# A change to a kernel

A Trainium2 kernel in Tile. Each change is traced through the code before it is run; then its result is given, and at the end why.

## The inputs

From the reference program:

~~~python
D_MODEL = 1024
BATCH = 1
SEQ = 1024
DEPTH = 1
DEC_BATCH = 8
DEC_SEQ = 8
PAST_LEN = 4096
PAGE_SIZE = 128
N_HEADS = 8
N_KV_HEADS = 2
HEAD_DIM = 64
GQA_GROUP = N_HEADS // N_KV_HEADS
IDX_HEADS = 8
IDX_DIM = 64
TOPK_MAX = 256
Q_BLOCK = 128
GLA_HEADS = 4
GLA_DK_TOT = D_MODEL // 2
GLA_DV_TOT = D_MODEL
GLA_DK = GLA_DK_TOT // GLA_HEADS
GLA_DV = GLA_DV_TOT // GLA_HEADS
GATE_RANK = 16
GATE_TAU = 16.0
GLA_CHUNK = 64
D_FF = 4 * D_MODEL
NORM_EPS = 1e-5
DN_ALPHA = (2 * DEPTH) ** 0.25
DN_BETA = (8 * DEPTH) ** -0.25
PROJ_SPLITS = (
    ('q_a', N_HEADS * HEAD_DIM),
    ('k_a', N_KV_HEADS * HEAD_DIM),
    ('v_a', N_KV_HEADS * HEAD_DIM),
    ('q_i', IDX_HEADS * IDX_DIM),
    ('k_i', IDX_DIM),
    ('w_i', IDX_HEADS),
    ('q_b', GLA_DK_TOT),
    ('k_b', GLA_DK_TOT),
    ('v_b', GLA_DV_TOT),
    ('g_b', GLA_DV_TOT),
    ('a_b', GATE_RANK),
    ('gate_a', D_MODEL),
    ('gate_b', D_MODEL),
)
kernel_name = 'dsa_gla_gated_hybrid_step'
def setup_inputs(seed: int = 0) -> dict:
    key = jax.random.key(seed)
    ks = jax.random.split(key, 24)
    f32 = jnp.float32
    n_pages = PAST_LEN // PAGE_SIZE
    used = DEC_BATCH * n_pages
    n_pool = used + max(1, used // 4)
    def nrm(k, shape, scale):
        return jax.random.normal(k, shape, f32) * scale
    page_table = jax.random.permutation(ks[0], n_pool)[:used].reshape(DEC_BATCH, n_pages).astype(jnp.int32)
    return {
        'x_prompt': nrm(ks[1], (BATCH, SEQ, D_MODEL), 1.0),
        'x_sample': nrm(ks[2], (DEC_BATCH, DEC_SEQ, D_MODEL), 1.0),
        'cache_k': nrm(ks[3], (DEPTH, n_pool, PAGE_SIZE, N_KV_HEADS, HEAD_DIM), 1.0),
        'cache_v': nrm(ks[4], (DEPTH, n_pool, PAGE_SIZE, N_KV_HEADS, HEAD_DIM), 1.0),
        'cache_kidx': nrm(ks[5], (DEPTH, n_pool, PAGE_SIZE, IDX_DIM), 1.0),
        'state_gla': nrm(ks[6], (DEPTH, DEC_BATCH, GLA_HEADS, GLA_DK, GLA_DV), 0.5),
        'page_table': page_table,
        'w_in': nrm(ks[7], (DEPTH, D_MODEL, D_IN), D_MODEL ** -0.5),
        'w_alpha2': nrm(ks[8], (DEPTH, GATE_RANK, GLA_DK_TOT), GATE_RANK ** -0.5),
        'b_alpha': nrm(ks[9], (DEPTH, GLA_DK_TOT), 0.1),
        'gla_norm_g': 1.0 + nrm(ks[10], (DEPTH, GLA_DV), 0.02),
        'w_attn_o': nrm(ks[11], (DEPTH, N_HEADS * HEAD_DIM, D_MODEL), (N_HEADS * HEAD_DIM) ** -0.5),
        'w_gla_o': nrm(ks[12], (DEPTH, GLA_DV_TOT, D_MODEL), GLA_DV_TOT ** -0.5),
        'w_out': nrm(ks[13], (DEPTH, D_MODEL, D_MODEL), DN_BETA * D_MODEL ** -0.5),
        'ln1_g': 1.0 + nrm(ks[14], (DEPTH, D_MODEL), 0.02),
        'ln1_b': nrm(ks[15], (DEPTH, D_MODEL), 0.02),
        'w_ff1': nrm(ks[16], (DEPTH, D_MODEL, D_FF), D_MODEL ** -0.5),
        'w_ff2': nrm(ks[17], (DEPTH, D_FF, D_MODEL), DN_BETA * D_FF ** -0.5),
        'ln2_g': 1.0 + nrm(ks[18], (DEPTH, D_MODEL), 0.02),
        'ln2_b': nrm(ks[19], (DEPTH, D_MODEL), 0.02),
    }
def setup_inputs(seed=0):
    import zlib
    import numpy as np
    out = dict(_drawn_inputs(seed))
    spreads = {}
    factors = {'gla_norm_g': 25.03,
     'ln1_g': 2.757,
     'ln1_b': 2.762,
     'ln2_g': 8.436,
     'ln2_b': 8.232,
     'cache_k': 3.815,
     'cache_v': 2.992,
     'cache_kidx': 3.147}
    for name, (base, spread) in spreads.items():
        noise = np.random.default_rng([zlib.crc32(name.encode()), seed]).standard_normal(out[name].shape)
        drawn = base * np.exp(spread * noise) if base else spread * noise
        out[name] = __import__('jax').numpy.asarray(drawn.astype(out[name].dtype))
    for name, factor in factors.items():
        out[name] = (out[name] * factor).astype(out[name].dtype)
    return out
~~~

## The kernel

This version passes the check below. Parts that the changes do not touch are left out, as marked.

~~~python
from collections import deque
from contextlib import ExitStack
import numpy as np
import concourse.bacc as bacc
import concourse.bass as bass
import concourse.tile as tile
from concourse import bass_utils, mybir
from concourse._compat import with_exitstack
from concourse.masks import make_identity
F32 = mybir.dt.float32
F32R = mybir.dt.float32r
BF = mybir.dt.bfloat16
# ... lines 13 to 15 left out
OP = mybir.AluOpType
# ... lines 17 to 19 left out
P = 128
TP = 1024
TS = 64
T = TP + TS
KT = 8
NB = 8
PAST = 4096
KEYS = PAST + TS
HALF = 2048
SW = HALF + TS
# ... lines 30 to 35 stand in the diff
NPG = 34
QIS = 4
NPX = 8
NBP = 32
NBS = 6
NRW = 6
# ... lines 42 to 55 left out
NAHL = 4
# ... lines 57 to 78 left out
def f32(ap):
    return ap.bitcast(F32)
def view(ap, offset, dims):
    return bass.AP(tensor=ap.tensor, offset=ap.offset + offset, ap=[list(d) for d in dims])
class Counted(Exception):
    pass
class Clock:
# ... lines 86 to 93 left out
        self.after = {}
# ... lines 95 to 99 left out
    def take(self, tile, name, tag, bufs):
        k = (name, self.seen.get((name, None), 0))
# ... lines 102 to 105 left out
        if self.uses:
            free = self.free.setdefault(tag, [0.0] * bufs)
            self.left[n] = (self.uses.get(k, 0), tag)
# ... lines 109 to 111 left out
            else:
                t = self.t["pe"] + 3.0
                self.owed[tag] = self.owed.get(tag, 0) + 1
                self.short.append((tag, name))
            self.after[n] = t
        return tile
    def drop(self, n):
        k = self.key.get(n)
# ... lines 120 to 122 left out
        if n in self.left:
# ... lines 124 to 126 left out
            else:
                del self.left[n]
                if self.owed.get(tag, 0):
                    self.owed[tag] -= 1
                else:
                    self.free[tag].append(self.used[n])
    @staticmethod
    def span(ap):
# ... lines 135 to 138 left out
        lo = ap.offset % max(d[0][0], 1)
        return name, lo, lo + 1 + sum((c - 1) * abs(s) for s, c in list(d)[1:])
    def ready(self, ap):
        name, lo, hi = self.span(ap)
        return max((t for a, b, t in self.written.get(name, ()) if a < hi and b > lo), default=0.0)
    def bank(self, tile):
        name = tile.tensor.name
        self.psum.add(name)
        free = [i for i in range(8) if self.banks[i] is None or self.banks[i] not in self.pinned]
        i = min(free, key=lambda i: self.used.get(self.banks[i], 0.0))
        self.after[name] = self.used.get(self.banks[i], 0.0)
        self.banks[i] = name
    def cost(self, e, op, outs, ins):
# ... lines 152 to 157 left out
        if e == "dve":
            return 0.069 + n * {"reciprocal": 0.00625, "tensor_tensor_scan": 0.0021}.get(op, 0.00104) + 0.06 * (aps > 3)
# ... lines 160 to 177 left out
    def note(self, e, op, a, k):
        ap = [x for x in a if isinstance(x, bass.AP)]
        outs = [k[n] for n in ("out", "accum_out") if isinstance(k.get(n), bass.AP)]
        ins = [x for n, x in k.items() if n not in ("out", "accum_out") and isinstance(x, bass.AP)]
        if isinstance(k.get("out"), bass.AP):
# ... lines 183 to 189 left out
        start = max([self.t[e]] + [self.ready(x) for x in ins] + [self.after.get(x.tensor.name, 0.0) for x in outs])
        held = e in self.shared and self.locks(e, op, outs, ins)
        if held:
            for lo, hi in self.shared["pool" if e == "dve" else "dve"]:
                if lo <= start < hi:
                    start = hi
        if e == "act" and "dma" not in op:
            f = {AF.Ln: 1, AF.Sqrt: 2, AF.Exp: 0, AF.Tanh: 0}.get(a[2] if len(a) > 2 else k.get("func"), self.table)
# ... lines 198 to 201 left out
        if held:
            self.shared[e].append((start, end))
        if "dma" in op:
            x = outs[0]
            n = x.size() if callable(x.size) else x.size
            self.ring[e] = max(self.ring.get(e, 0.0), end + 0.6) + 4 * n / 360e3
            if e == "sp":
                self.fly.append(self.ring[e])
            end = self.ring[e] + DMAL
        lag = LAGS.get(e, LAG) + (POOLLAG * (end - start) if e == "pool" and "dma" not in op else 0.0)
        for x in ins + outs:
            name = x.tensor.name
            self.used[name] = max(self.used.get(name, 0.0), end + lag)
        for x in outs:
            name, lo, hi = self.span(x)
            w = [r for r in self.written.get(name, ()) if not (lo <= r[0] and r[1] <= hi)]
            self.written[name] = w + [(lo, hi, end + lag)]
        for x in ins + outs:
            self.drop(x.tensor.name)
class Engine:
    def __init__(self, clock, raw, name):
        self.clock, self.raw, self.name = clock, raw, name
    def __getattr__(self, op):
        f = getattr(self.raw, op)
# ... lines 226 to 230 left out
class Stream:
# ... lines 232 to 240 left out
    def step(self):
# ... lines 242 to 249 left out
        elif y:
            self.need = y
class Order:
# ... lines 253 to 255 left out
    def add(self, gen, engines=("dve", "act"), slack=2.0, margin=None, at=None):
# ... lines 257 to 259 left out
    def run(self, until):
        c = self.clock
        while not all(s.done for s in list(until)):
            now = c.t["pe"]
            best = None
            for s in self.streams:
                w = s.when()
                if w is None:
                    continue
# ... lines 269 to 280 left out
def hybrid_step(ctx, tc, A, O, uses):
# ... lines 282 to 284 left out
    pe, dve, act, pool, sp = eng
    psum = ctx.enter_context(tc.tile_pool(name="psum", bufs=8, space=PSUM))
    dram = ctx.enter_context(tc.tile_pool(name="dram", bufs=1, space=DRAM))
# ... lines 288 to 294 left out
    at_s = [dram.tile([512, 2, 384], F32R, name=f"at_s{c}") for c in range(3)]
    ga_s = [dram.tile([2, P, T], F32, name=f"ga_s{f}") for f in range(8)]
    mk_s = dram.tile([P, 2 * T], BF, name="mk_s")
    def bank(name, pin=False):
        t = psum.tile([P, 512], F32, name=name, tag="bank", bufs=8)
        clock.bank(t)
        if pin:
            clock.pinned.add(t.tensor.name)
        return t
# ... lines 304 to 307 left out
    def xpage(name, dt=F32, shape=(P, 2, 384)):
# ... lines 309 to 312 left out
    env = locals()
    with ExitStack() as ph:
        front(ph, tc, env, A, O)
    with ExitStack() as ph:
        back(ph, tc, env, A, O)
# ... lines 318 to 321 left out
def front(ph, tc, env, A, O):
    nc = tc.nc
    clock = env["clock"]
    pe, dve, act, pool, sp = env["eng"]
    bank, unpin, const, idf = env["bank"], env["unpin"], env["const"], env["idf"]
    qa_s, ka_s, va_s, ob_s, at_s, ga_s = (env[n] for n in ("qa_s", "ka_s", "va_s", "ob_s", "at_s", "ga_s"))
    pgs = ph.enter_context(tc.tile_pool(name="pgs", bufs=1))
    env["deep"] = 1 << 30
    env["alone"] = ()
    gpool = ph.enter_context(tc.tile_pool(name="csg", bufs=1))
    phase = ph.enter_context(ExitStack())
    cs = [phase.enter_context(tc.tile_pool(name="csa", bufs=1, reuse_waits="tile"))]
    order = Order(clock)
    def page(name, dt=F32, shape=None):
        return clock.take(pgs.tile(shape or [P, T], dt, name=name, tag="pg", bufs=NPG), name, "pg", NPG)
# ... lines 337 to 359 left out
    sp.dma_start(ptab, view(A["page_table"], 0, [[0, P], [32, 8], [1, 32]]))
# ... lines 361 to 364 left out
    def w_load(i):
        src, kt, m = jobs[i][0]
        pages = []
        for k0 in range(0, kt, 1024 // m):
            kn = min(1024 // m, kt - k0)
            r = page(f"wr{i}_{k0}", F32, [P, kn, m])
            sp.dma_start(r, src[:, k0:k0 + kn, :])
            pages.append([r, None, kn])
        wt[i] = pages
    def w_split(i):
        for n, e in enumerate(wt[i]):
# ... lines 376 to 382 left out
    def w_get(i):
        while state["split"] <= min(i + (i not in env["alone"]), len(jobs) - 1):
            while state["dma"] <= min(state["split"] + (1 if i < env["deep"] else 2), len(jobs) - 1):
# ... lines 386 to 403 left out
    for c, (c0, n) in enumerate(CH):
# ... lines 405 to 442 left out
    raw = {}
# ... lines 444 to 446 left out
        raw[n] = l = page(f"kir{qq}{p}", F32R, [P, 1024])
        sp.dma_start(f32(l.rearrange("p (g k) -> p g k", g=8)),
                     view(ci_s[p // 2], (p % 2 * 64 + qq * 16) * 8192, [[P, P], [16384, 8], [1, P]]))
    for c, (c0, n) in enumerate(CH):
# ... lines 451 to 525 left out
    def fmajor(w, c, name):
        c0, n = CH[c]
        ps = bank(name, True)
# ... lines 529 to 535 left out
    def to_stacks(ps, c, st):
        c0, n = CH[c]
# ... lines 538 to 545 left out
    def qi_job(f):
        def run(w):
            st = [page(f"qi{2 * f + e}", F32R) for e in range(2)]
# ... lines 549 to 554 left out
    def misc_job(w):
        for c in range(3):
            c0, n = CH[c]
# ... lines 558 to 575 left out
    def qa_job(f):
        def run(w):
            st = [page(f"qa{2 * f + e}", F32R) for e in range(2)]
# ... lines 579 to 629 left out
    def idx_sample():
# ... lines 631 to 668 left out
        def sums(p, r, n, po, first, last):
# ... lines 670 to 712 left out
    def ka_job(w):
        st = [page(f"ka{i}", F32R) for i in range(4)]
        for c in range(3):
            c0, n = CH[c]
# ... lines 717 to 736 left out
    def va_job(w):
        vf[0] = page("vf")
        for c in range(3):
            c0, n = CH[c]
# ... lines 741 to 743 left out
        order.add(va_tail(vf.pop(0)), at=0)
# ... lines 745 to 764 left out
        def __init__(self, name, tiles, sign=0):
# ... lines 766 to 831 left out
        for qt in (0, 1):
# ... lines 833 to 835 left out
    def top_sample():
# ... lines 837 to 857 left out
        lo, hi, nx = g.m, gt_, gc
        dve.tensor_scalar(hi, g.u, 31, -1, op0=OP.arith_shift_right, op1=OP.bitwise_xor)
        dve.scalar_tensor_tensor(g.u, hi, 0x7fffffff, g.u, op0=OP.bitwise_and, op1=OP.bitwise_xor)
        dve.tensor_scalar(lo, g.u, 0xffff, None, op0=OP.bitwise_and)
        dve.tensor_scalar(lo, lo, 1.0, None, op0=OP.add)
        dve.tensor_scalar(hi, lo, 16, None, op0=OP.arith_shift_right)
        dve.tensor_scalar(nx, g.u, 16, None, op0=OP.arith_shift_right)
        dve.tensor_tensor(hi, hi, nx, op=OP.add)
        dve.tensor_scalar(hi, hi, 16, None, op0=OP.logical_shift_left)
        dve.tensor_scalar(lo, lo, 0xffff, None, op0=OP.bitwise_and)
        dve.tensor_tensor(nx, hi, lo, op=OP.bitwise_or)
# ... lines 869 to 876 left out
        ps = pairs(prt[:, 0:2])
# ... lines 878 to 894 left out
        ps = pairs(prt[:, 0:2])
# ... lines 896 to 921 left out
        sp.dma_start(env["mk_s"][:, :SW], mk["s"][:, :SW])
    G = [dict() for _ in range(4)]
    def qkb_job(h, key, scale):
        def run(w):
            t = page(f"g{key}{h}")
            for c in range(3):
                c0, n = CH[c]
                ps = yield from fmajor(w, c, f"{key}b{h}_{c}")
                act.activation(t[:, c0:c0 + n], ps[:, :n], AF.Copy, scale=scale)
            G[h][key] = t
        return run
    def vb_job(h):
        def run(w):
            v = [page(f"gv{h}{i}", F32, [P, 4, 256]) for i in range(2)] + [csg(f"gvs{h % 2}", [P, 256])]
            for t0 in range(0, 9, 2):
                ps = bank("psv", True)
                for t in range(t0, min(t0 + 2, 9)):
                    m = P if t < 8 else TS
# ... lines 940 to 944 left out
                else:
                    act.activation(v[2][:TS], ps[:TS, :256], AF.Copy)
            G[h]["v"] = v
        return run
    def gla_pre(h):
# ... lines 950 to 953 left out
        for c in range(3):
            c0, n = CH[c]
            s = slice(c0, c0 + n)
# ... lines 957 to 986 left out
    def gla(h):
# ... lines 988 to 993 left out
        ps = bank("psas")
        pe.matmul(ps[:TS, :TS], k[:, TP:T], q[:, TP:T], start=True, stop=True)
        pe.transpose(ps[:TS, P:2 * P], k[:, TP:T], idf)
        ats = csg("ats", [TS, TS])
        dve.tensor_tensor(ats, ps[:TS, :TS], bde, op=OP.mult)
        kts = csg("kts", [TS, P])
        act.activation(kts, ps[:TS, P:2 * P], AF.Copy)
        qz = small("gqz", 512).rearrange("p (a b) -> p a b", b=TS)
        pool.tensor_tensor(qz, q[:, None, TP:T].to_broadcast([P, 8, TS]), bcol, op=OP.mult)
        st = {}
        def half(i):
            st[i] = page(f"gst{i}", F32, [P, 4, 256])
            sp.dma_start(st[i], A["state"][4 * i:4 * i + 4, h].rearrange("b k v -> k b v"))
        half(0)
        def sample():
            po = bank("pos", True)
            dve.memset(ssq[64:128, 8:9], 1.0)
            yield [ats, vs[:TS]]
            pe.matmul(po[:TS, :256], ats, vs[:TS], start=True, stop=False)
            for i in range(2):
                kz = small("gkz", 512).rearrange("p (a b) -> p a b", b=P)
                pool.tensor_tensor(kz[:TS], kts[:, None, :].to_broadcast([TS, 4, P]),
                                   brow[:, 4 * i:4 * i + 4, None].to_broadcast([TS, 4, P]), op=OP.mult)
                yield [st[i], qz]
                for b in range(4):
                    pe.matmul(po[:TS, :256], qz[:, 4 * i + b, :], st[i][:, b, :], start=False, stop=i == 1 and b == 3)
                if i == 0:
                    half(1)
                for j in range(2):
                    yield [kz]
                    pu = bank("pus")
                    for x in range(2):
                        pe.matmul(pu[:, x * 256:(x + 1) * 256], kz[:TS, 2 * j + x, :], vs[:TS], start=True, stop=True)
                    for x in range(2):
# ... lines 1028 to 1031 left out
                        dve.scalar_tensor_tensor(st[i][:, b, :], st[i][:, b, :], la, u, op0=OP.mult, op1=OP.add)
                sp.dma_start(O["gla_s"][4 * i:4 * i + 4, h].rearrange("b k v -> k b v"), st[i])
            unpin(po)
            yield [po]
            act.activation(vs[:TS], po[:TS, :256], AF.Square, accum_out=ssq[:TS, 8:9])
            act.activation(vs[:TS], po[:TS, :256], AF.Copy)
# ... lines 1038 to 1055 left out
        at, kt = yield from quads(0)
# ... lines 1057 to 1102 left out
        for ci in range(9):
            v = (va, vb)[ci // 4][:, ci % 4, :] if ci < 8 else vs[:TS]
            m = P if ci < 8 else TS
# ... lines 1106 to 1109 left out
    def g_job(h, j):
        def run(w):
# ... lines 1112 to 1114 left out
            for c in range(3):
                c0, n = CH[c]
# ... lines 1117 to 1120 left out
                for tt in range(c0 // P, (c0 + n + P - 1) // P):
                    x0 = tt * P - c0
                    if tt < 8:
                        pe.transpose(po[:, x0:x0 + P], o[tt // 4][:, tt % 4, js], idf)
                    else:
                        pe.transpose(po[:, x0:x0 + TS], o[2][:TS, js], idf[:TS, :TS])
                dve.scalar_tensor_tensor(t[:, :n], t[:, :n], 1.0, pg[:, :n], op0=OP.add, op1=OP.mult)
                dve.scalar_tensor_tensor(t[:, :n], po[:, :n], gn5[:, j:j + 1], t[:, :n], op0=OP.mult, op1=OP.mult)
                sp.dma_start(ob_s[2 * h + j][:, c0:c0 + n], t[:, :n])
        return run
    def gate_job(f, i):
        def run(w):
            t = page(f"gate{i}{f}")
            for c in range(3):
                c0, n = CH[c]
                ps = yield from fmajor(w, c, f"gate{i}{f}_{c}")
                act.activation(t[:, c0:c0 + n], ps[:, :n], AF.Tanh, scale=0.5)
            sp.dma_start(ga_s[f][i], t)
        return run
    units = [(qt, 2 * g + hp) for g in range(2) for qt in range(7, -1, -1) for hp in range(2)]
# ... lines 1141 to 1143 left out
    def loadq(i):
        if i < len(units):
            qt, hp = units[i]
            qs[i] = clock.take(cs[0].tile([P, 2, P], F32R, name=f"qq{qt}{hp}", tag="qq", bufs=3), f"qq{qt}{hp}", "qq", 3)
            sp.dma_start(f32(qs[i]), f32(qa_s[2 * hp:2 * hp + 2, :, qt * P:(qt + 1) * P].rearrange("h p q -> p h q")))
# ... lines 1149 to 1156 left out
    def at_load():
        yield lambda: s_gl.done and s_tp.done and state["job"] >= mark["start"]
        phase.close()
        cs[0] = ph.enter_context(tc.tile_pool(name="csb", bufs=1, reuse_waits="tile"))
# ... lines 1161 to 1163 left out
    def at_soft():
# ... lines 1165 to 1168 left out
        def norm(x):
# ... lines 1170 to 1172 left out
            done.append((x[0], x[1], x[2]))
            if len(done) == 2:
                soft.append((x[0], [d[2] for d in done]))
# ... lines 1176 to 1178 left out
        for i, (qt, hp) in enumerate(units):
            yield lambda: len(soft) < 2
            loadq(i + 2)
            q = qs.pop(i)
            g = hp // 2
# ... lines 1184 to 1186 left out
            w = (qt + 1) * P
# ... lines 1188 to 1190 left out
            for h in range(2):
                p = pair[:, h] if w <= 512 else page("pp", F32, [P, TP])
                mx = tiny("mx", 4)
                for j in range(nk):
                    k0 = j * 512
                    n = min(512, w - k0)
                    yield [q, ka[0], ka[1]]
                    ps = bank("psq")
                    pe.matmul(ps[:, :n], q[:, h], ka[0][:, k0:k0 + n], start=True, stop=False)
                    pe.matmul(ps[:, :n], q[:, h], ka[1][:, k0:k0 + n], start=False, stop=True)
                    dve.tensor_tensor_reduce(out=p[:, k0:k0 + n], in0=ps[:, :n], in1=mk[qt][:, k0:k0 + n], scale=1.0, scalar=NEG,
# ... lines 1202 to 1205 left out
                fly.append(((qt, hp), h, p, mx))
# ... lines 1207 to 1218 left out
    def at_pv():
        tails = deque()
        def tail(qt, hp, po):
# ... lines 1222 to 1226 left out
            unpin(po)
            yield [o[:64]]
            hl = clock.take(cs[0].tile([P, 256], F32R, name="ahl", tag="ahl", bufs=NAHL), "ahl", "ahl", NAHL)
# ... lines 1230 to 1239 stand in the diff
                if tails[0][1] is None:
                    tails.popleft()
        for _ in units:
            yield lambda: len(soft) > 0
            (qt, hp), pd = soft[0]
            vp = kv["v", hp // 2]
            po = bank("pov", True)[:, :256]
            pend = deque()
            def flush(kt, m, hl, last):
                for j in range(m):
                    for e in range(2):
                        pe.matmul(po, vp[:, kt + j], hl[:, e, 256 * j:256 * j + 256],
                                  start=kt + j + e == 0, stop=last and j == m - 1 and e == 1)
            for kt in range(0, qt + 1, 2):
                yield pd
                m = min(2, qt + 1 - kt)
# ... lines 1256 to 1259 left out
                hl = page("phl", F32R, [P, 2, 512])
                act.activation(hl[:, 0, :256 * m], pt, AF.Copy)
                dve.tensor_sub(hl[:, 1, :256 * m], pt, f32(hl[:, 0, :256 * m]))
                pend.append((kt, m, hl))
# ... lines 1264 to 1275 left out
            tails.append([tail(qt, hp, po), ()])
            kv["pv"] = kv.get("pv", 0) + 1
# ... lines 1278 to 1282 left out
    def job(src, run, cond=None):
        jobs.append([src, run, cond])
# ... lines 1285 to 1294 left out
    def more_gates(n):
        for _ in range(n):
            if gates:
                f, i = gates.pop(0)
# ... lines 1299 to 1318 left out
    def ob_load():
        yield lambda: state["job"] >= merge_at - OBLEAD
        fly = deque()
        for j, s in enumerate((slice(0, 384), slice(384, T))):
            for k in range(8):
                if j == 0:
                    obr.append(page(f"obl{k}", F32R))
# ... lines 1326 to 1328 left out
                fly.append(f32(obr[k][:, s]))
                gone.append((k, s))
    def ob_split():
        for c, (c0, n) in enumerate(CH):
            s = slice(c0, c0 + n)
            for k in range(8):
                yield lambda: any(i == k and o.start <= s.start and s.stop <= o.stop for i, o in gone)
                yield [f32(obr[k][:, s])]
                if c == 0:
                    ob.append((page(f"obh{k}", F32R), obr[k]))
# ... lines 1339 to 1347 left out
    def gated_job(f):
        def run(w):
# ... lines 1350 to 1352 left out
            gt = gts.pop(f)
            for c in range(3):
                c0, n = CH[c]
                if c == 2 and late:
                    late.popleft()()
                s = slice(c0, c0 + n)
# ... lines 1359 to 1365 left out
            late.append(lambda: sp.dma_start(ga_s[f][1], gt))
        return run
    for f in range(8):
        job((A["wgo"][f], 8, P), gated_job(f))
    at = {}
    mix_at = len(jobs)
# ... lines 1372 to 1378 stand in the diff
            at[k, c] = (t[:, 0, :n], t[:, 1, :n])
    gp = {}
    sums = env["sums"] = []
# ... lines 1382 to 1388 stand in the diff
    def mix(i, w):
        f, c = divmod(i, 2)
        if c or i == 0:
            yield [x for k in range(4) for x in at[k, c]]
        if late and c == 0:
# ... lines 1394 to 1400 stand in the diff
        g, t = gp.pop(i)
        dve.scalar_tensor_tensor(g, g, 1.0, ps, op0=OP.add, op1=OP.mult)
# ... lines 1403 to 1409 stand in the diff
        act.activation(m[:, 0], g, AF.Copy, scale=0.5)
        dve.scalar_tensor_tensor(m[:, 1], g, 0.5, f32(m[:, 0]), op0=OP.mult, op1=OP.subtract)
        mg.append((m[:, 0], m[:, 1]))
# ... lines 1413 to 1419 left out
    mg, zt = [], {}
    resid = env["resid"] = []
    rsum = env["rsum"] = env["both"].tile([P, 384], F32, name="rsum", tag="rsum", bufs=1)
    project_at = len(jobs)
    def x_load(f):
        if f < 8:
            zt[f] = env["xpage"](f"zx{f}")
            sp.dma_start(zt[f], A["xT"][f:f + 2, :, 0:384].rearrange("f p t -> p f t"))
    def project_job(f):
        def run(w):
            if f % 2 == 0:
                x_load(f + 2)
            elif late:
                late.popleft()()
            yield [mg[7][1]]
            ps = bank("pwo", True)[:, :384]
            yield from mm3(ps, w[0], w[1], [x[0] for x in mg], [x[1] for x in mg])
# ... lines 1437 to 1441 left out
            elif f:
                pool.tensor_tensor(rsum, rsum, z[:, f % 2], op=OP.add)
            if f % 2:
                resid.append(z)
# ... lines 1446 to 1476 left out
    order.add(at_load(), at=0)
    order.add(ob_load(), engines=(), at=0)
    order.add(ob_split(), slack=1.0, at=2)
    s_pv = order.add(at_pv(), margin=M_PV, at=1)
    s_sf = order.add(at_soft(), margin=M_SF, at=2)
    env.update(ka_n=ka_n, v_n=v_n, ix_k=ix_k, ix_v=ix_v, p_b=p_b, p_q=p_q)
    order.run([s_ip, s_is])
    order.run(list(order.streams))
def back(ph, tc, env, A, O):
    nc = tc.nc
    pe, dve, act, pool, sp = env["eng"]
    clock, bank, unpin, const, lnp = (env[n] for n in ("clock", "bank", "unpin", "const", "lnp"))
    idf = env["idf"]
    order = Order(clock)
    at_s, ga_s = env["at_s"], env["ga_s"]
    ka_n, v_n, ix_k, ix_v, p_b, p_q = (env[n] for n in ("ka_n", "v_n", "ix_k", "ix_v", "p_b", "p_q"))
    pgs = ph.enter_context(tc.tile_pool(name="bpg", bufs=1, reuse_waits="tile"))
    def page(name, dt=F32R):
        return clock.take(pgs.tile([P, 2, 384], dt, name=name, tag="pg", bufs=NBP), name, "bpg", NBP)
    xpage = env["xpage"]
    def wide(name, dt=F32R, shape=(P, 2, 512)):
# ... lines 1498 to 1508 left out
    for name, shape, bufs in (("cw", [P, 2, 512], NCW), ("pg", [P, 2, 384], NBP), ("sm", [P, 384], NBS), ("bw", [P, 2, 512], NBW)):
        pgs.tile(shape, F32, name=f"first_{name}", tag=name, bufs=bufs)
    on = own("on", [P, P])
# ... lines 1512 to 1514 left out
    class Weights:
        def __init__(self, name, make):
            self.name, self.make = name, make
            self.src, self.raw, self.t, self.split = [], deque(), {}, 0
        def add(self, src, k):
            self.src.append((src, k))
            return len(self.src) - 1
        def load(self):
            i = self.split + len(self.raw)
            src, kt = self.src[i]
            rs = []
            if self is W and 3 <= i < 8:
                r = wide(f"{self.name}r{i}", F32, [P, 8, P])
                sp.dma_start(r, src)
                rs = [r[:, 0:4], r[:, 4:8]]
            for k in range(0, 0 if rs else kt, 4):
                r = clock.take(pgs.tile([P, 4, P], F32, name=f"{self.name}r{i}_{k}", tag="rw", bufs=NRW), f"{self.name}r{i}_{k}", "brw", NRW)
                sp.dma_start(r, src[:, k:k + 4, :])
                rs.append(r)
            self.raw.append(rs)
        def landed(self, n):
            return [r for rs in list(self.raw)[:n] for r in rs]
        def ahead(self, i, splits, raws):
            while self.split < min(i + splits + 1, len(self.src)):
                if not self.raw:
                    self.load()
                ts = self.t[self.split] = []
                for k, r in enumerate(self.raw.popleft()):
                    t = self.make(self.split)(f"{self.name}{self.split}_{k}", F32R, [P, 2, 4, P])
                    act.activation(t[:, 0], r, AF.Copy)
                    sub(t[:, 1], r, f32(t[:, 0]))
                    ts.append(t)
                self.split += 1
            while (n := self.split + len(self.raw)) < len(self.src) and sum(map(len, self.raw)) + self.src[n][1] // 4 <= raws:
                self.load()
        def get(self, i, splits=1, raws=4):
            self.ahead(i, splits, raws)
            ts = self.t.pop(i)
            return [t[:, 0, k, :] for t in ts for k in range(4)], [t[:, 1, k, :] for t in ts for k in range(4)]
# ... lines 1554 to 1561 stand in the diff
    V = Weights("v", lambda i: wide)
    def mm3(ps, w, r, ks=None):
        n = len(r)
        for k in ks or range(n):
            pe.matmul(ps, w[0][k], r[k][0], start=k == 0, stop=False)
            pe.matmul(ps, w[0][k], r[k][1], start=False, stop=False)
            pe.matmul(ps, w[1][k], r[k][0], start=False, stop=k == n - 1)
            if k % 2:
                yield ()
# ... lines 1571 to 1577 stand in the diff
            if k == 0:
                pm = bank("plm")
            pe.matmul(pm[:, :n], on, x, start=k == 0, stop=k == len(last))
# ... lines 1581 to 1598 left out
        for j, o in enumerate(off):
# ... lines 1600 to 1607 left out
        for j, o in enumerate(off):
# ... lines 1609 to 1611 left out
        for f in range(10):
            if f < 8:
                dve.scalar_tensor_tensor(z[f], z[f], lnp[:, gi, f:f + 1], r[:, :n], op0=OP.mult, op1=OP.mult)
                run.append(emit(f, z[f], lnp[:, gi + 1, f:f + 1]))
# ... lines 1616 to 1619 left out
        normed.add((tag, c))
    norms = []
    def norm(*a):
        norms.append(order.add(ln(*a), at=sum(not x.done for x in norms)))
    def add(s, z, f):
        if f == 1:
            pool.tensor_tensor(s, z[0], z[1], op=OP.add)
# ... lines 1627 to 1633 stand in the diff
            yield ()
            yield ()
            dve.scalar_tensor_tensor(t[:, 1, :n], z, b, f32(t[:, 0, :n]), op0=OP.add, op1=OP.subtract)
# ... lines 1637 to 1643 stand in the diff
            if f < 8:
                zt.append(make(f"z{f}{c}", F32))
                sp.dma_start(zt[-1][:, :, :n], A["xT"][f:f + 2, :, c0:c0 + n].rearrange("f p t -> p f t"))
        x_load(0)
        for f in range(8):
# ... lines 1649 to 1652 left out
            w = get(f)
            ps = bank("pwo", True)
            yield from mm3(ps[:, :n], w, [mg[k, c] for k in range(8)])
            unpin(ps)
            z.append(zt[f // 2][:, f % 2, :n])
            yield [z[f]]
            dve.scalar_tensor_tensor(z[f], z[f], ALPHA, ps[:, :n], op0=OP.mult, op1=OP.add)
            if f < 7 or c < 2:
                add(s[:, :n], z, f)
        norm(c, z, s[:, :n], 0, emit_h(c), 1)
# ... lines 1663 to 1674 stand in the diff
        norm(0, zs, env["rsum"], 0, emit_h(0), 1)
        yield from outputs(1, lambda f: W.get(f, 2, NRW), page)
    blocks = deque()
    used = []
    kraw, vraw = {}, {}
    tall = own("tall", [P, 4, TS])
# ... lines 1681 to 1683 left out
    def k_load(n):
# ... lines 1685 to 1687 left out
        r = wide(f"ckr{n}", F32)
# ... lines 1689 to 1696 left out
    def k_split(n):
        r = kraw.pop(n)
        h = wide(f"ckh{n}")
        l = wide(f"ckl{n}")
# ... lines 1701 to 1703 left out
    def v_load(n):
# ... lines 1705 to 1707 left out
        r = wide(f"cvr{n}", F32)
# ... lines 1709 to 1713 left out
    def at_scores():
        yield lambda: "start" in flags
        sp.dma_start(msk[:, :SW], env["mk_s"][:, :SW])
        for n in range(KAHEAD):
            k_load(n)
        cb3, cq3 = (wide(f"sel{i}", F32, [P, 1024])[:, :512] for i in range(2))
# ... lines 1720 to 1730 left out
        for p in range(4):
            aq = own("aq", [P, 8, 16], F32R)
            sp.dma_start(f32(aq), f32(env["qa_s"][:, :, TP + 16 * p:TP + 16 * p + 16].rearrange("h p q -> p h q")))
# ... lines 1734 to 1738 left out
            for g in range(2):
                for e in range(2):
                    for par in range(2):
                        r = ((par + e) % 2) * 64
                        x = q6[g * 64:g * 64 + 64, 0, e, 0, 4 * g + par:4 * g + par + 3:2, :]
                        x = view(x, 0, [x.ap[0], [256 + 64, 2], x.ap[1], x.ap[2]])
                        dve.tensor_copy(x, f32(aq[r:r + 64, 4 * g + par:4 * g + par + 3:2]).rearrange("p h (b q) -> p b h q", b=2))
                yield ()
            S = [None] * 4 + [own("ast", [P, TS], bufs=2)]
            mx = own("amx", [P, 9], bufs=2)
            sm = own("asm", [P, 8], bufs=2)
            def scores(ps, n, kb, k0, mcol):
                first = True
                for b2 in range(2):
                    kh, kl = kb[b2]
                    pe.matmul(ps[:, :n], qz[:, b2, 0], kh, start=first, stop=False)
                    pe.matmul(ps[:, :n], qz[:, b2, 0], kl, start=False, stop=False)
                    pe.matmul(ps[:, :n], qz[:, b2, 1], kh, start=False, stop=False)
                    first = False
                hf = min(k0 // HALF, 1)
                pe.matmul(ps[:, :n], selp[:, hf, p, :], msk[:, k0 - hf * HALF:k0 - hf * HALF + n], start=False, stop=True)
                i = k0 // 1024
                so, si = S[i][:, k0 - 1024 * i:k0 - 1024 * i + n], ps[:, :n]
# ... lines 1762 to 1764 left out
            for qq in range(4):
                yield lambda: len(used) >= 4 * (p - 1) + qq
                S[qq] = xpage(f"as{p}{qq}", F32, [P, 1024])
# ... lines 1768 to 1781 left out
            scores(ps, TS, [(ka_n[:, 0], ka_n[:, 1])] * 2, PAST, 8)
# ... lines 1783 to 1793 left out
            blocks.append(S)
    def at_values():
        for p in range(4):
# ... lines 1797 to 1799 left out
            def part(n, src, vb, first, last):
                m = P if n > 1 else TS
# ... lines 1802 to 1804 left out
                pl = xpage("ptl", F32R, [P, 4, 2, 2, 64])
# ... lines 1806 to 1810 left out
                for b2 in range(2):
                    for j in range(n):
                        pe.matmul(po[b2].rearrange("p (l d) -> p l d", l=2), pl[:m, j, b2], vb[b2][:m, :, j, :],
                                  start=first and j == 0, stop=last)
            for blk in range(8):
                n = p * 8 + blk
                r = vraw.pop(n)
                vb = []
                for b2 in range(2):
                    yield [r[:, b2]]
                    t = wide(f"cv{n}{b2}")
                    act.activation(t[:, 0], r[:, b2], AF.Copy)
                    sub(t[:, 1], r[:, b2], f32(t[:, 0]))
                    vb.append(t)
                if blk + VAHEAD < 8:
                    v_load(n + VAHEAD)
                x0 = (blk % 2) * 512
                yield from part(4, S[blk // 2][:, x0:x0 + 512], [t.rearrange("p e (j d) -> p e j d", j=4) for t in vb], blk == 0, False)
                if blk % 2:
                    used.append(0)
# ... lines 1831 to 1835 left out
            for b2 in range(2):
# ... lines 1837 to 1842 left out
                os_.append(o)
            for b2 in range(2):
# ... lines 1845 to 1847 left out
                pe.transpose(pt[:, :TS], os_[b2][:64], idf[:64, :64])
# ... lines 1849 to 1852 left out
        hl = [small(f"tahl{e}", F32R)[:, :4 * TS] for e in range(2)]
        t2 = tall.rearrange("p h q -> p (h q)")
        act.activation(hl[0], t2, AF.Copy)
# ... lines 1856 to 1869 stand in the diff
        gt = {}
        def gates(f):
            if f < 8:
                gt[f] = wide(f"gt{f}", F32, [P, 2, 384])
                sp.dma_start(gt[f][:, :, :n2], ga_s[f][:, :, c2:c2 + n2].rearrange("i p t -> p i t"))
        V.load(), V.load()
        at = []
        for k in range(4):
            t = wide(f"at{k}")
            sp.dma_start(f32(t[:, :, :n2]), f32(at_s[2][k * P:(k + 1) * P, :, :n2]))
            at.append((t[:, 0, :n2], t[:, 1, :n2]))
        gates(0), gates(1)
        def split(f):
            g = gt.pop(f)[:, 0, :n2]
            t = xpage(f"mg{f}2", F32R)
            act.activation(t[:, 0, :n2], g, AF.Copy, scale=0.5)
            dve.scalar_tensor_tensor(t[:, 1, :n2], g, 0.5, f32(t[:, 0, :n2]), op0=OP.mult, op1=OP.subtract)
            mg[f, 2] = (t[:, 0, :n2], t[:, 1, :n2])
        for f in range(8):
            yield V.landed(1 if f else 2)
            w = V.get(f, 1, 1)
            yield [w[1][3]] + [x for k in range(4) for x in at[k]]
            ps = bank("pma", True)
            yield from mm3(ps[:, :n2], w, at)
            unpin(ps)
            g, t = (gt[f][:, i, :n2] for i in range(2))
            yield [g]
            dve.scalar_tensor_tensor(g, g, 1.0, ps[:, :n2], op0=OP.add, op1=OP.mult)
            pool.tensor_tensor(g, g, t, op=OP.add)
            yield [g]
            split(f)
# ... lines 1901 to 1907 stand in the diff
                for k in ks:
                    if f == 0 or len(ks) > 1:
                        yield lambda: (k, c) in hc
                        yield [hc[k, c][1]]
                    h, l = hc[k, c]
                    pe.matmul(ps[f][:, :n], w[0][k], h, start=k == 0, stop=False)
                    pe.matmul(ps[f][:, :n], w[0][k], l, start=False, stop=False)
                    pe.matmul(ps[f][:, :n], w[1][k], h, start=False, stop=k == 7)
                if ks[-1] == 7:
                    unpin(ps[f])
# ... lines 1918 to 1930 stand in the diff
        t = page(f"a{f}{c}")
        act.activation(t[:, 0, :n], r[:, :n], AF.Copy)
# ... lines 1933 to 1939 stand in the diff
            for p, w in zip(ps, ws):
                yield from mm3(p[:, :n], w, r, ks)
        for f, p in enumerate(ps):
            unpin(p)
# ... lines 1944 to 1956 stand in the diff
        if first:
            h, l = hc[f, c]
            dve.scalar_tensor_tensor(o, f32(h), ALPHA, ps[:, :n], op0=OP.mult, op1=OP.add)
            dve.scalar_tensor_tensor(o, f32(l), ALPHA, o, op0=OP.mult, op1=OP.add)
        else:
# ... lines 1962 to 1978 stand in the diff
        for f in range(8):
            W.add(A["wff2"][f][:, k0:k0 + np_, :], np_)
# ... lines 1981 to 2021 stand in the diff
                        if f < 7 or c < 2:
                            add(s[c][:, :n], z[c], f)
                        if f == 7:
# ... lines 2025 to 2028 left out
    order.add(at_values(), margin=M_VA)
    order.add(at_scores(), margin=M_SC)
    order.add(merge(), margin=M_SD)
    order.add(main(), engines=())
# ... lines 2033 to 2035 left out
def arrange(inp):
    f = {k: np.asarray(v) for k, v in inp.items()}
    cont = np.ascontiguousarray
    x = np.concatenate([f["x_prompt"].reshape(TP, 1024), f["x_sample"].reshape(TS, 1024)], 0)
# ... lines 2040 to 2099 left out
~~~

## The check

Each version is built for the chip and then run in the instruction-level simulator with its race detector on. The run must end, and the outputs must be finite and agree with the reference within bounds. A version can fail by a data race, a semaphore race, a deadlock, NaN or inf, wrong values, a read of memory that it has not written, or a refusal by the build. The simulator fills memory that was never written with NaN and refuses most reads of bytes that still belong to an earlier tile. Tile gives a tile its slot at its first write; tiles of one tag take their slots in the order in which the code first writes them, while other ready work may be reordered; a deadlock over slots is found when the kernel is built.

## Change 1, to the kernel above

~~~diff
--- before.py
+++ after.py
@@ -30,6 +30,7 @@
 NPOOL = 320
 TOPK = 256
 CH = ((0, 384), (384, 384), (768, 320))
+BC = ((0, 384), (384, 352), (736, 352))
 BIG = float(2.0 ** 100)
 NEG = -3.0e38
 ALPHA = 2.0 ** 0.25
@@ -1230,10 +1231,11 @@
             act.activation(hl[0:64], o[:64], AF.Copy)
             sub(hl[64:128], o[:64], f32(hl[0:64]))
             yield [hl]
-            c, x0 = qt // 3, (qt % 3) * P
-            for e in range(2):
-                sp.dma_start(view(f32(at_s[c]), 2 * hp * 64 * 768 + e * 384 + x0, [[768, 64], [64 * 768, 2], [1, P]]),
-                             f32(hl[e * 64:e * 64 + 64].rearrange("p (h q) -> p h q", q=P)))
+            for c, (c0, n) in enumerate(BC):
+                lo, hi = max(qt * P, c0), min(qt * P + P, c0 + n)
+                for e in range(2 if lo < hi else 0):
+                    sp.dma_start(view(f32(at_s[c]), 2 * hp * 64 * 768 + e * 384 + lo - c0, [[768, 64], [64 * 768, 2], [1, hi - lo]]),
+                                 f32(hl[e * 64:e * 64 + 64].rearrange("p (h q) -> p h q", q=P)[:, :, lo - qt * P:hi - qt * P]))
         def step():
             while tails and all(clock.ready(x) <= clock.t["pe"] + 0.3 for x in tails[0][1]):
                 tails[0][1] = next(tails[0][0], None)
@@ -1372,7 +1374,7 @@
     env["deep"] = mix_at - DEEP
     env["alone"] = (merge_at,)
     def branch_load(c):
-        n = CH[c][1]
+        n = BC[c][1]
         for k in range(4):
             t = page(f"at{k}{c}", F32R, [P, 2, 384])
             sp.dma_start(f32(t[:, :, :n]), f32(at_s[c][k * P:(k + 1) * P, :, :n]))
@@ -1382,7 +1384,7 @@
     def gp_load(i):
         if i < 16:
             f, c = divmod(i, 2)
-            c0, n = CH[c]
+            c0, n = BC[c]
             t = page("mgp", F32, [P, 2, 384])
             gp[i] = t[:, 0, :n], t[:, 1, :n]
             sp.dma_start(t[:, :, :n], ga_s[f][:, :, c0:c0 + n].rearrange("i p t -> p i t"))
@@ -1394,7 +1396,7 @@
             late.popleft()()
         for x in range(2 if i == 0 else i + GAHEAD, i + GAHEAD + 1):
             gp_load(x)
-        ps = bank("pma", True)[:, :CH[c][1]]
+        ps = bank("pma", True)[:, :BC[c][1]]
         r = [at[k, c] for k in range(4)]
         yield from mm3(ps, w[0], w[1], [x[0] for x in r], [x[1] for x in r])
         unpin(ps)
@@ -1403,7 +1405,7 @@
         if c:
             if f % 2 == 0:
                 sums.append(env["xpage"](f"sum{f}"))
-            dve.tensor_tensor(sums[-1][:, f % 2], g, t, op=OP.add)
+            dve.tensor_tensor(sums[-1][:, f % 2, :BC[c][1]], g, t, op=OP.add)
             return
         dve.tensor_tensor(g, g, t, op=OP.add)
         m = page(f"mg{f}", F32R, [P, 2, 384])
@@ -1554,8 +1556,6 @@
     def w_tile(name, dt, shape):
         return clock.take(pgs.tile(shape, dt, name=name, tag="bw", bufs=NBW), name, "bbw", NBW)
     def place(i):
-        if 12 <= i < 20:
-            return xpage
         return wide if (i < 12 or i >= last_at) and i % 4 >= 2 else w_tile
     flags = set()
     W = Weights("w", place)
@@ -1571,7 +1571,7 @@
     mg, hc, acc = {}, {}, {}
     normed = set()
     def ln(c, z, s, gi, emit, tag):
-        n = CH[c][1]
+        n = BC[c][1]
         last = z[7:] if c == 2 else []
         for k, x in enumerate([s] + last):
             yield [x]
@@ -1627,7 +1627,7 @@
         elif f:
             pool.tensor_tensor(s, s, z[f], op=OP.add)
     def emit_h(c):
-        n = CH[c][1]
+        n = BC[c][1]
         def emit(f, z, b):
             t = page(f"h{f}{c}") if c < 2 else xpage(f"h{f}{c}", F32R)
             act.activation(t[:, 0, :n], z, AF.Identity, bias=b)
@@ -1637,7 +1637,7 @@
             hc[f, c] = (t[:, 0, :n], t[:, 1, :n])
         return emit
     def outputs(c, get, make):
-        c0, n = CH[c]
+        c0, n = BC[c]
         z, zt = [], []
         s = small("ls")
         def x_load(f):
@@ -1663,12 +1663,12 @@
     for f in range(8):
         W.add(A["wout"][f], 8)
     def project():
-        raw, zs = ([x[f][:, i] for f in range(4) for i in range(2)] for x in (env["sums"], env["resid"]))
+        raw, zs = ([x[f][:, i, :BC[c][1]] for f in range(4) for i in range(2)] for c, x in ((1, env["sums"]), (0, env["resid"])))
         for _ in range(7):
             W.load()
         W.ahead(0, 0, NRW)
         for f in range(8):
-            st = page(f"mg{f}")
+            st = page(f"mg{f}")[:, :, :BC[1][1]]
             act.activation(st[:, 0], raw[f], AF.Copy, scale=0.5)
             dve.scalar_tensor_tensor(st[:, 1], raw[f], 0.5, f32(st[:, 0]), op0=OP.mult, op1=OP.subtract)
             mg[f, 1] = (st[:, 0], st[:, 1])
@@ -1856,14 +1856,14 @@
         dve.tensor_sub(hl[1], t2, f32(hl[0]))
         for g in range(2):
             for e in range(2):
-                pool.dma_start(view(f32(at_s[2]), g * 256 * 768 + e * 384 + 256, [[768, 64], [64 * 768, 4], [1, TS]]),
+                pool.dma_start(view(f32(at_s[2]), g * 256 * 768 + e * 384 + 288, [[768, 64], [64 * 768, 4], [1, TS]]),
                                f32(hl[e][g * 64:g * 64 + 64].rearrange("p (h q) -> p h q", h=4)))
         flags.add("samples")
     for f in range(8):
         V.add(A["wao"][f], 4)
     for f in range(8):
         V.add(A["wout"][f], 8)
-    c2, n2 = CH[2]
+    c2, n2 = BC[2]
     def merge():
         yield lambda: "samples" in flags
         yield [at_s[2]]
@@ -1901,7 +1901,7 @@
             gates(f + 2)
         yield from outputs(2, lambda f: V.get(8 + f, 1, 2), wide)
     def ff1_first(ws, c, a):
-        n = CH[c][1]
+        n = BC[c][1]
         ps = [bank("pf1", True) for _ in ws]
         for ks in [[k] for k in range(KFIRST)] + [list(range(KFIRST, 8))]:
             for f, w in enumerate(ws):
@@ -1918,13 +1918,13 @@
                     ff1_out(ps[f], f, c, a)
                 yield ()
     def ff1_unit(w, f, c, a):
-        n = CH[c][1]
+        n = BC[c][1]
         ps = bank("pf1", True)
         yield from mm3(ps[:, :n], w, [hc[k, c] for k in range(8)])
         unpin(ps)
         ff1_out(ps, f, c, a)
     def ff1_out(ps, f, c, a):
-        n = CH[c][1]
+        n = BC[c][1]
         r = small("fr")
         act.activation(r[:, :n], ps[:, :n], AF.Relu)
         dve.tensor_tensor(r[:, :n], r[:, :n], ps[:, :n], op=OP.mult)
@@ -1933,7 +1933,7 @@
         sub(t[:, 1, :n], r[:, :n], f32(t[:, 0, :n]))
         a[f, c] = (t[:, 0, :n], t[:, 1, :n])
     def ff2_pair(ws, c, a, np_):
-        n = CH[c][1]
+        n = BC[c][1]
         r = [a[k, c] for k in range(np_)]
         ps = [bank("pf2", True) for _ in ws]
         for ks in (range(np_ - 1), range(np_ - 1, np_)):
@@ -1944,13 +1944,13 @@
             ff2_out(p, f, c, True)
         yield ()
     def ff2_unit(w, f, c, a, np_, first):
-        n = CH[c][1]
+        n = BC[c][1]
         ps = bank("pf2", True)
         yield from mm3(ps[:, :n], w, [a[k, c] for k in range(np_)])
         unpin(ps)
         return ff2_out(ps, f, c, first)
     def ff2_out(ps, f, c, first):
-        n = CH[c][1]
+        n = BC[c][1]
         if first and f % 2 == 0:
             acc[f // 2, c] = page(f"acc{f}{c}", F32)
         o = acc[f // 2, c][:, f % 2, :n]
@@ -1962,17 +1962,17 @@
             dve.tensor_tensor(o, o, ps[:, :n], op=OP.add)
         return o
     def emit_y(c):
-        c0, n = CH[c]
+        c0, n = BC[c]
         def emit(f, z, b):
             act.activation(z, z, AF.Identity, bias=b)
             sp.dma_start(O["yT"][f][:, c0:c0 + n], z)
             yield ()
         return emit
-    plan = [((0, 1), k, 4) for k in range(0, 32, 4)] + [((2,), k, 8) for k in range(0, 32, 8)]
+    plan = [((0,), 0, 4), ((0,), 4, 4)] + [((0,), k, 8) for k in range(8, 32, 8)] + [((1, 2), k, 4) for k in range(0, 32, 4)]
     first = []
     for cc, k0, np_ in plan:
         first.append(len(W.src))
-        if cc == (2,) and k0 == 0:
+        if cc == (1, 2) and k0 == 0:
             last_at = first[-1]
         for f in range(np_):
             W.add(A["wff1"][k0 + f], 8)
@@ -1981,41 +1981,25 @@
     def feed():
         for i0, (cc, k0, np_) in zip(first, plan):
             a, z, s = {}, {c: [] for c in cc}, {}
-            if k0 == 0:
-                ws = {}
-                for c in cc:
-                    for f in range(np_ + 8):
-                        if c == cc[0]:
-                            ws[f] = W.get(i0 + f, 2 if c == 2 else min(2, np_ + 7 - f), NRW)
-                        if c == 1 and f in (np_ + 3, np_ + 6):
-                            W.ahead(i0 + np_ + 7, (f - np_) // 3, NRW)
-                        w = ws[f] if c < cc[-1] else ws.pop(f)
-                        if f < np_ == 4:
-                            w4 = [w] if f == 0 else w4 + [w]
-                            if f == 3:
-                                yield from ff1_first(w4, c, a)
-                        elif f < np_:
-                            if f == 0:
-                                yield lambda: (1, c) in normed
-                            yield from ff1_unit(w, f, c, a)
-                        elif f == np_:
-                            w0 = w
-                        elif f == np_ + 1:
-                            yield from ff2_pair((w0, w), c, a, np_)
-                        else:
-                            yield from ff2_unit(w, f - np_, c, a, np_, True)
+            def get(f):
+                return W.get(i0 + f, 2, NRW)
+            if i0 == first[0]:
+                w4 = [W.get(i0 + f, min(2, 3 - f), NRW) for f in range(4)]
+                yield from ff1_first(w4, 0, a)
+                del w4
                 flags.add("start")
-                continue
             else:
                 for f in range(np_):
-                    w = W.get(i0 + f, *((2, NRW) if cc == (2,) else ()))
+                    w = get(f)
                     for c in cc:
+                        if k0 == 0 and f == 0:
+                            yield lambda: (1, c) in normed
                         yield from ff1_unit(w, f, c, a)
             for f in range(8):
-                w = W.get(i0 + np_ + f, *((2, NRW) if cc == (2,) else ()))
+                w = get(np_ + f)
                 for c in cc:
-                    n = CH[c][1]
-                    z[c].append((yield from ff2_unit(w, f, c, a, np_, False)))
+                    n = BC[c][1]
+                    z[c].append((yield from ff2_unit(w, f, c, a, np_, k0 == 0)))
                     if k0 + np_ == 32:
                         if f == 0:
                             s[c] = small("ls")
~~~

### Trace

1. The diff, in order.
 - `BC` is added: (0,384), (384,352), (736,352).
 - The `at_pv` tail stores each query tile into `at_s[c]`, split at `BC` edges.
 - `branch_load`, `gp_load`, `mix` and the `sums` write go to `BC` widths (tags "pg" and "bank", and xpage).
 - `place` drops xpage for weights 12 to 19, which now use tag "bw".
 - `ln`, `emit_h`, `outputs`, `project`, `merge`, `ff1_*`, `ff2_*` and `emit_y` go to `BC` widths.
 - The sample store into `at_s[2]` moves from column 256 to 288.
 - `plan` becomes column block 0 alone (np 4, 4, 8, 8, 8), then (1,2) together (eight times np 4). `last_at` moves.
 - `feed` is rewritten: every get uses `(2, NRW)` and "start" is set earlier.

2. Do the three blocks cover T=1088? 0+384=384, 384+352=736, 736+352=1088. There is no gap or overlap, and each width fits 384-wide pages and one 512-column bank.

3. Tail store, by hand.
 - qt=0: c=0 gives lo=0, hi=128. For c=1, lo=384 and hi=128, so `range(0)`.
 - qt=5: 640 to 768. c=1 gives lo=640, hi=736, destination column 256, 96 wide, source 0:96. c=2 gives lo=736, hi=768, column 0, 32 wide, source 96:128.
 - qt=6 goes to c=2 column 32; qt=7 to column 160, ending at 288.
 - Samples: `e * 384 + 288`, 64 wide, end at 352 = n2.

 Columns 0 to 351 of `at_s[2]` are each written once. Both sides of each DMA have shape [64, 2, hi-lo], with partitions only in dim 0 of the SBUF side. The Trainium skill says later dims stay inside a partition, and here they do.

4. Does any reader go past what is written?
 - `branch_load` reads `:n` for c=0,1: 384 and 352, both covered by qt 0 to 5.
 - `sums` is written `:BC[c][1]` with c=1, so 352. `project` takes `raw` as `x[f][:, i, :352]`, and `zs` from `resid` at 384. The generator pairs (1, sums) and (0, resid) correctly.
 - `st = page(...)[:, :, :352]` matches `raw[f]`, and `mg[f,1]` is 352 wide against `ps[:, :n]` in `outputs(1)`.
 - `merge` reads `ga_s[f][:, :, 736:1088]`. The `gate_job` tile and `gt` in `gated_job` span all of T, so the bytes exist under the DRAM tile that Tile tracks.
 - `rsum` stays at 384, for block 0 only.

 No read of unwritten bytes appears.

5. FF arithmetic.
 - First plan entry: `i0 == first[0]` runs `ff1_first` for f 0 to 3, c=0, then eight `ff2_unit` with first = `k0 == 0` = True.
 - Second entry, k0=4: first is False, so it accumulates.
 - Blocks k=8, 16, 24 with np 8 reach 32. Then `k0 + np_ == 32` finishes c=0.
 - For (1,2), k0=0 sets `acc` for both blocks, and k0=28 finishes.

 The k range 0 to 31 is covered once per block. `W.add` order matches: 8 wout, then 12, 12, 16, 16, 16, so `last_at` = 80, and the index `i0 + np_ + f` hits wff2. The residual through `hc[f, c]` is added exactly once.

6. Is `hc` present when `ff1_unit` reads it? For c=1 and c=2, `if k0 == 0 and f == 0` waits on `(1, c) in normed`. For c=0, `ff1_first` waits on each `(k, c) in hc`. That closes the KeyError question.

7. Pages, `NBP` = 32.
 - Phase 0: h0 8, h1 8, acc0 4, a 8 = 28. The next chunk's a pages wait for ff2 matmuls coded earlier.
 - At the start: mg1 8, z1 4, h0 8, h1 8, a 4 = 32. acc0 then needs mg1 or z1 pages, and mg1's readers (`outputs(1)`) precede.
 - Phase (1,2): h1 8, acc0 up to 4, acc1 4, acc2 4, a 8 = 28.

 No cycle.

8. xpage, `NPX` = 8. Weights leave this tag, so fewer users remain, among them sums/resid, `as`, `ptl`, `mg f2`, `h f2`. Relief only.

9. Tag "bw": do weights 12 to 19 fit? `np_`=4 gives one tile each, three live with splits 2. Weights 8 and 9 hold four during `ff1_first`, while `min(2, 3 - f)` stops the split at 11. For 20 to 79 an ff1 weight has two tiles and three weights are ahead, so six. `NBW` is in omitted lines. If it is smaller, the split of i+2 waits for weight i, whose matmuls need only h0 and earlier pages. No cycle.

10. Tag "rw", `NRW` = 6, shared by W and V. Previously most gets used `raws=4`, leaving two slots for V; now W may fill all six. Can V starve W, or the reverse? During phase 0 a V load waits for a W raw. That raw's split needs only "bw" slots, which main's own matmuls free, and main does not depend on `merge` there. V loads then get slots in turn. Closed for i < 80.

11. The same at i=80. `get(0)` splits 80, 81, 82 (82 in the wide tag) and can hold raws 83, 84, 85 = six slots. Main then waits for (1,1), and after one unit for (1,2). If `merge` still had V loads to make, they would need slots whose splits are coded later: 83's split takes a wide slot behind merge's own wides, while 84's takes "bw". A cycle is possible if `NBW` is only four. Whether merge is finished by then is timing: "start" now comes after four ff1 units, and 68 weights' worth of block 0 remain. That is roughly 230 µs of matmul, before the sample attention's own PE time is added, against about 34 MB of cache and 34 MB of weights by DMA, roughly 190 µs at 360 GB/s. That leaves room but no certainty. The old (2,) phase also took `(2, NRW)` before its wait, with more time before it. This stays open.

12. Small tag: two `ls` are live in the last chunk for (1,2), as many as (0,1) held before, and `fr` is short-lived. PSUM: one pinned bank per unit, and four in `ff1_first`, unpinned at the last k. No new pinned bank is held across the wait at i=80, since the wait precedes `bank("pf1", True)`.

13. Races: every moved access is on tiles Tile tracks, and the DRAM pieces in `at_s[2]` are disjoint (0 to 287 from `sp`, 288 to 351 from `pool`). The reader in `merge` depends on both.

14. Weighing. Values, shapes and coverage all close. The riskiest new access is V's raw-tile load against W's six raws at weight 80. It is eased by the early "start" flag, and in phase 0 by splits that depend only on main. A slot deadlock there is possible but not shown by the printed lines. The forecast is that the version passes, with deadlock as the main alternative.

Verdict before the run: it passes the check (chance of passing: 68 in 100).

### Result

The version deadlocked.

~~~text
DeadlockException: Deadlock detected!
Tile vr0_0_17365 (needed by I-17366, InstDMACopy from kernel.py::228) is waiting for a slot of tag 'rw' of pool 'bpg' (bufs=6); all of that tag's slots are held by wr83_0_16209, wr83_4_16211, wr84_0_16273, wr85_0_16275, wr86_0_16349, wr87_0_16351.
If the tiles on a line above must be live at the same time, raise bufs= for their tag or give some of them another tag.
  line 2070, in kernel: nc = build(arrays, uses)[0]
  line 2063, in build: with tile.TileContext(nc) as tc:
~~~

## Trying a fix

Step 11 found it: `wr83_0` to `wr87_0` are its six `rw` raws after `get(0)` at weight 80. `vr0_0` is merge's first `V.load()`, yet main waits for `(1, 2)` before splitting 83. Two slots must stay free, from weight 79 on.

~~~diff
--- before.py
+++ after.py
@@ -1983,5 +1983,5 @@
             a, z, s = {}, {c: [] for c in cc}, {}
             def get(f):
-                return W.get(i0 + f, 2, NRW)
+                return W.get(i0 + f, 2, NRW if cc == (1, 2) else NRW - 2)
             if i0 == first[0]:
                 w4 = [W.get(i0 + f, min(2, 3 - f), NRW) for f in range(4)]
@@ -1990,9 +1990,9 @@
                 flags.add("start")
             else:
+                if k0 == 0:
+                    yield lambda: all((1, c) in normed for c in cc)
                 for f in range(np_):
                     w = get(f)
                     for c in cc:
-                        if k0 == 0 and f == 0:
-                            yield lambda: (1, c) in normed
                         yield from ff1_unit(w, f, c, a)
             for f in range(8):
~~~

At weight 79 main holds at most four unsplit raws, 82 and 83, and then waits before `get(0)`. `merge` never holds more than two V raws, so six slots suffice, and 82 takes no wide tile before the wait. The unprinted counts `NBW` and `NCW`, and a page or small-tile cycle that the first deadlock hid, remain the risks. A pass is more likely than not. Chance of passing: 69 in 100.

The patched version passed the check.

The pass bears out step 11's cycle and that both hunks together break it; neither was tested alone, and the patched version was not run on a chip. The patch cures the fault. "Two slots must stay free, from weight 79 on" holds only until `(1, 2)` is normed: `NRW` returns afterwards. Given up are the wider raw look-ahead for most of block 0 and the overlap of weight 80's get and first c=1 unit with `merge`.

## Why change 1 failed

The rule, from the code and the message: two streams share one tag, so neither may fill it before a wait that the other can satisfy only by loads into it that it has still to make. Before the change, after the k0=0 entry of (0, 1), the other seven entries called `W.get` with its defaults, at most four raws, so V kept room while they ran.

On a chip. The build stops while the instructions are being ordered, so no program exists and nothing reaches a chip.

The trace in hindsight. Step 11 reached the place and left it open on timing: "That leaves room but no certainty." It leaned on rough bandwidth figures for `merge` having made its V loads before weight 80, but even the first had no slot. No line ties `get` of weight 80 to `merge`'s progress, so the estimate could not close it.

Its count is also wrong: "raws 83, 84, 85 = six" is four; 83 gives two and 84 to 87 four more. Its condition "if `NBW` is only four" is not needed: whatever that count is, the split of 83 is coded after main's wait. Its "`get(0)` splits 80, 81, 82" is loose, since 80 and 81 are split by the gets of 78 and 79. Step 1's "every get uses `(2, NRW)`" is not exact: the `w4` line uses `min(2, 3 - f)` splits, as step 9 says.

Its remark that the old (2,) phase also took `(2, NRW)` before its wait was right, but the entries in front of that phase held fewer raws. Step 10's "needs only "bw" slots" is false for weight 82 and weight 83: their raws are loaded before the get of weight 80, and `place` puts their splits in the wide tag, which the sample attention and `merge` also use. Its "Closed for i < 80" rests on splits freeing slots in turn; no run shows that part alone, since the patched version also lowers the cap there.

To carry over. When a change reorders phases or raises a prefetch bound on a tag shared by two streams, count the slots one stream holds at each wait on the other. If they and the other stream's needs exceed `bufs`, look for a line that orders the other stream's loads first, not an estimate of time.
